# A change to a kernel

A Trainium2 kernel in raw Bass. Each change is traced through the code before it is run; then its result is given, and at the end why.

## The inputs

From the reference program:

~~~python
D_MODEL = 1024
BATCH = 1
SEQ = 512
DEPTH = 1
DEC_BATCH = 8
DEC_SEQ = 4
PAST_LEN = 4096
PAGE_SIZE = 128
D_CONV = D_MODEL
CONV_WIDTH = 31
CONV_BUF = CONV_WIDTH - 1
M_HEADS = 4
D_M = 2 * D_MODEL
DV = D_M // M_HEADS
DK = DV // 2
D_QK = M_HEADS * DK
D_FF = 4 * D_MODEL
CHUNK = 128
EPS = 1e-6
FGATE_BIAS_INIT = 3.0
IN_SIZES = (D_CONV, D_CONV, D_QK, D_QK, D_M, D_M, M_HEADS, M_HEADS, D_MODEL, D_MODEL)
D_IN = sum(IN_SIZES)
kernel_name = "conformer_mlstm_gated_hybrid_step"
_drawn_inputs = setup_inputs
def setup_inputs(seed: int = 0) -> dict:
    key = jax.random.key(seed)
    ks = jax.random.split(key, 32)
    nrm = jax.random.normal
    f32 = jnp.float32
    x_prompt = nrm(ks[0], (BATCH, SEQ, D_MODEL), f32)
    x_sample = nrm(ks[1], (DEC_BATCH, DEC_SEQ, D_MODEL), f32)
    state_conv = nrm(ks[2], (DEPTH, DEC_BATCH, CONV_BUF, D_CONV), f32)
    state_C = 0.1 * nrm(ks[3], (DEPTH, DEC_BATCH, M_HEADS, DV, DK), f32)
    state_n = 0.5 * nrm(ks[4], (DEPTH, DEC_BATCH, M_HEADS, DK), f32)
    state_m = nrm(ks[5], (DEPTH, DEC_BATCH, M_HEADS), f32)
    def gain(k, n):
        return 1.0 + 0.05 * nrm(k, (DEPTH, n), f32)
    f_start = sum(IN_SIZES[:7])
    b_in = 0.02 * nrm(ks[8], (DEPTH, D_IN), f32)
    b_in = b_in.at[:, f_start:f_start + M_HEADS].add(FGATE_BIAS_INIT)
    return {
        "x_prompt": x_prompt,
        "x_sample": x_sample,
        "state_conv": state_conv,
        "state_C": state_C,
        "state_n": state_n,
        "state_m": state_m,
        "g_pre_mix": gain(ks[6], D_MODEL),
        "w_in": nrm(ks[7], (DEPTH, D_MODEL, D_IN), f32) * D_MODEL ** -0.5,
        "b_in": b_in,
        "w_dw": nrm(ks[9], (DEPTH, CONV_WIDTH, D_CONV), f32) * CONV_WIDTH ** -0.5,
        "b_dw": 0.02 * nrm(ks[10], (DEPTH, D_CONV), f32),
        "g_cln": gain(ks[11], D_CONV),
        "b_cln": 0.02 * nrm(ks[12], (DEPTH, D_CONV), f32),
        "w_conv_out": nrm(ks[13], (DEPTH, D_CONV, D_MODEL), f32) * D_CONV ** -0.5,
        "g_mh": gain(ks[14], D_M),
        "w_m_out": nrm(ks[15], (DEPTH, D_M, D_MODEL), f32) * D_M ** -0.5,
        "w_o": nrm(ks[16], (DEPTH, D_MODEL, D_MODEL), f32) * D_MODEL ** -0.5,
        "g_post_mix": gain(ks[17], D_MODEL),
        "g_pre_ff": gain(ks[18], D_MODEL),
        "w_ff1": nrm(ks[19], (DEPTH, D_MODEL, D_FF), f32) * D_MODEL ** -0.5,
        "b_ff1": 0.02 * nrm(ks[20], (DEPTH, D_FF), f32),
        "w_ff2": nrm(ks[21], (DEPTH, D_FF, D_MODEL), f32) * D_FF ** -0.5,
        "b_ff2": 0.02 * nrm(ks[22], (DEPTH, D_MODEL), f32),
        "g_post_ff": gain(ks[23], D_MODEL),
    }
def setup_inputs(seed=0):
    import zlib
    import numpy as np
    out = dict(_drawn_inputs(seed))
    spreads = {}
    factors = {'b_cln': 5.042, 'b_ff1': 4.228, 'b_ff2': 6.01}
    for name, (base, spread) in spreads.items():
        noise = np.random.default_rng([zlib.crc32(name.encode()), seed]).standard_normal(out[name].shape)
        drawn = base * np.exp(spread * noise) if base else spread * noise
        out[name] = __import__('jax').numpy.asarray(drawn.astype(out[name].dtype))
    for name, factor in factors.items():
        out[name] = (out[name] * factor).astype(out[name].dtype)
    return out
~~~

## The kernel

This version passes the check below. Parts that the changes do not touch are left out, as marked.

~~~python
import concourse.bass as bass
from concourse import mybir
from contextlib import ExitStack
P = 128
D_MODEL = 1024
KT = D_MODEL // P
SEQ = 512
DEC_B, DEC_T = 8, 4
NS = DEC_B * DEC_T
TT = SEQ + NS
FRONT = 256
BACK = TT - FRONT
PARTS = ((0, FRONT), (FRONT, TT))
WIDTH = 31
# ... lines 15 to 17 left out
HEADS = 4
DV, DK = 512, 256
VT, QT = DV // P, DK // P
ST = SEQ // P
# ... lines 22 to 50 left out
for _name, _n in (("b_ug", 8), ("b_ua", 8), ("b_q", 8), ("b_k", 8), ("b_o", 16), ("b_gc", 8), ("b_gm", 8),
                  ("b_dw", 8), ("g_cln", 8), ("b_cln", 8), ("g_pre_mix", 8), ("g_mh", 16), ("g_post_mix", 8),
                  ("g_pre_ff", 8), ("b_ff1", 32), ("b_ff2", 8), ("g_post_ff", 8)):
    COLS[_name] = _at
    _at += _n
N_COLS = _at
R_NEGM, R_M, R_WINTER, R_WK, R_DEC = 0, TT, 2 * TT, 2 * TT + NS, 2 * TT + 2 * NS
N_ROW = R_DEC + DEC_B
PT_AT = [0, 512, 896, 1152]
N_PT = 1280
ORDER = [0, 2, 4, 6, 1, 3, 5, 7]
# ... lines 62 to 70 stand in the diff
    def loop(self, i, per):
        self.start, self.per, self.off = self.n, per, i * per
    def leave(self, turns):
        assert self.n - self.start == self.per, (self.n - self.start, self.per)
        self.n, self.off = self.start + self.per * turns, 0
    def add(self):
        self.n += 1
        return self.off + self.n
def hybrid_layer(nc, xT, wstream, w_gates, cols, b_gates, b_v, w_dw, hist, c_in, n_in, m_in,
# ... lines 80 to 86 left out
    with ctx:
# ... lines 88 to 104 left out
        ones = at("ones", [P, P], f32)
# ... lines 106 to 111 left out
        npn = at("npn", [P, HEADS, QT], f32)
        eps = at("eps", [P, 1], f32)
        warm = at("warm", [P, 1], f32)
        acol = at("acol", [P, ST + 1, HEADS], f32)
        wkcol = at("wkcol", [NS, HEADS], f32)
        mcol = at("mcol", [P, HEADS], f32)
# ... lines 118 to 137 left out
        vtok = at("vtok", [P, ST + 1, DV], f32)
        pt = at("pt", [P, N_PT], f32)
        kw = at("kw", [P, ST, DK], f32)
        hs0 = cursor[0]
        hs = at("hs", [P, DV], f32)
        kwh = at("kwh", [NS, DK], f32r, hs0)
        kwl = at("kwl", [NS, DK], f32, hs0 + DK * 4)
        qT = at("qT", [P, QT, TT], f32)
        kT = at("kT", [P, QT, TT], f32)
        hb = at("hb", [P, N_ROW], f32)
# ... lines 148 to 153 left out
        sqacc = at("sqacc", [P, SEQ], f32)
        rden = at("rden", [P, SEQ], f32)
        qm = at("qm", [P, QT, DEC_B * NS], f32)
        qn = at("qn", [P, QT, P], f32)
        pts = at("pts", [NS, P], f32)
        nd = at("nd", [P, QT, DEC_B], f32)
        kr = at("kr", [P, QT, DEC_B], f32)
        kws = at("kws", [NS, DK], f32, cursor[0])
# ... lines 162 to 165 left out
        sst = at("sst", [P, 8], f32)
        accp = at("accp", [P, 2, SEQ], f32)
        kn = at("kn", [P, QT, NS], f32, cursor[0])
        accs = at("accs", [P, 2, NS], f32)
# ... lines 170 to 193 left out
        psum = [ctx.enter_context(nc.psum_tensor(f"product{s}", [P, 2, 512], f32)) for s in range(2)]
        side = ctx.enter_context(nc.psum_tensor("side", [P, 4, 512], f32))
# ... lines 196 to 199 left out
        def sem(name):
            return ctx.enter_context(nc.semaphore(name))
        x_in = [sem(f"x_in{s}") for s in range(KT // 2)]
        const_in, gate_in, hist_in = sem("const_in"), sem("gate_in"), sem("hist_in")
        raw_in = [sem(f"raw_in{s}") for s in range(2)]
        hb_in, bv_in, x2_in = sem("hb_in"), sem("bv_in"), sem("x2_in")
        c_loaded = [sem(f"c_loaded{s}") for s in range(C_RING)]
        c_saved = [sem(f"c_saved{s}") for s in range(C_RING)]
        rows_out, conv_saved, cst_saved, small_saved, out_saved = (sem(n) for n in (
            "rows_out", "conv_saved", "cst_saved", "small_saved", "out_saved"))
        hi_done, lo_done, chunk_done = sem("hi_done"), sem("lo_done"), sem("chunk_done")
        ready = [sem(f"ready{s}") for s in range(2)]
        drained = [sem(f"drained{s}") for s in range(2)]
        pool_step, dve_step, ex_ready = sem("pool_step"), sem("dve_step"), sem("ex_ready")
        sq_ready, sq_added, stat_ready = sem("sq_ready"), sem("sq_added"), sem("stat_ready")
        ms_ready, root_ready, table_in = sem("ms_ready"), sem("root_ready"), sem("table_in")
        asmp_ready = sem("asmp_ready")
        tile_ready, opnd_hi, opnd_lo = sem("tile_ready"), sem("opnd_hi"), sem("opnd_lo")
        gw_hi, gw_lo, gates_ready, fx_ready, ln_ready, rex_ready, rex_done, rows_ready, rowT_ready, rowT_used = (
            sem(n) for n in ("gw_hi", "gw_lo", "gates_ready", "fx_ready", "ln_ready", "rex_ready", "rex_done",
                             "rows_ready", "rowT_ready", "rowT_used"))
        u_done, head_done = sem("u_done"), sem("head_done")
        kt_ready, kt_used = sem("kt_ready"), sem("kt_used")
        st_ready, w_diag, w_ready, pt_ready = sem("st_ready"), sem("w_diag"), sem("w_ready"), sem("pt_ready")
# ... lines 224 to 229 stand in the diff
            "hsq_ready", "hsum_ready", "ss_ready", "var_ready", "std_ready"))
        kl_ready, kst_ready = sem("kl_ready"), sem("kst_ready")
        np_ready, np_used, nn_ready = sem("np_ready"), sem("np_used"), sem("nn_ready")
        conv_ready, mean_ready, xc_ready, cn_ready, csg_ready = (sem(n) for n in (
            "conv_ready", "mean_ready", "xc_ready", "cn_ready", "csg_ready"))
        mem_hi, mem_lo, mixed, y_scaled = sem("mem_hi"), sem("mem_lo"), sem("mixed"), sem("y_scaled")
        x1_ready = [sem(f"x1_ready{s}") for s in range(2)]
        hidsq_ready, hid_hi, hid_lo = sem("hidsq_ready"), sem("hid_hi"), sem("hid_lo")
        out_ready = [sem(f"out_ready{s}") for s in range(2)]
        block = ctx.enter_context(nc.Block())
        def c(name, j):
            return col[:, bass.ds(COLS[name] + j, 1)]
        def tile(buf, j, lo=0, n=TT):
            return buf[:, bass.ds(j, 1), lo:lo + n]
# ... lines 244 to 250 left out
        def wait_drained(eng, h, name):
            n = USES.index(name)
            eng.wait_ge(drained[n % 2], USES_HEAD * h + (S_HEAD + n // 2 + 1))
        def spread(ap):
            return bass.AP(ap.tensor, ap.offset, [ap.ap[0], [APART, QUAD], [1, NS // QUAD]])
        def by_quad(ap):
            return ap.rearrange("p (j c) -> p j c", j=QUAD)
        def own_columns(ap):
            return bass.AP(ap.tensor, ap.offset, [ap.ap[0], [NS + DEC_T, DEC_B], [1, DEC_T]])
        def apart(eng):
            eng.nop(nofuse=True)
# ... lines 262 to 400 left out
        def _(act):
# ... lines 402 to 449 left out
            def glu(i, after={}):
                for k in range(4):
                    hi(i, 4, k + 3)
                    if k % 2 == 0:
                        j = 2 * i + k // 2
                        act.wait_ge(chunk_done, 4 * i + k + 1)
                        if k > 0:
                            act.wait_ge(drained[1], j)
                        act.activation(sg[:, :].rearrange("p (a t) -> p a t", a=1), slot(0), ACT.Sigmoid,
                                       bias=c("b_ug", j)).then_inc(drained[0], 1)
                    for step in after.get(k, ()):
                        step()
                act.wait_ge(drained[1], 2 * i + 2)
# ... lines 463 to 468 left out
            for s in range(ST + 1):
                n = P if s < ST else NS
                act.activation(acol[0:n, s, :], side[0:n, 3, 4 * s:4 * s + 4], ACT.Copy).then_inc(rowT_used, 1)
            act.activation(wkcol[:, :], side[0:NS, 3, 20:24], ACT.Copy).then_inc(rowT_used, 1)
            for j in range(QUAD):
                act.activation(mcol[NS * j:NS * (j + 1), :], side[0:NS, 3, 24:28], ACT.Exp, scale=-1.0).then_inc(rowT_used, 1)
            act.wait_ge(const_in, 48)
            act.wait_ge(pool_step, 22)
            with act.Fori(0, HEADS) as h:
                def use(name):
                    return wait_filled(act, h, name)
                def was_drained(name):
                    wait_drained(act, h, name)
                def split(k):
                    hi(h, PERHEAD, C_HEAD + k)
# ... lines 484 to 486 left out
                act.activation(hb[:, R_M:R_M + SEQ], hb[:, R_M:R_M + SEQ], ACT.Exp, scale=-1.0).then_inc(expm_ready, 1)
                act.wait_ge(rowT_used, ST + 6)
                act.activation(wkp[:, :], acol[:, 0:ST, bass.ds(h, 1)].rearrange("p s a -> p (s a)"), ACT.Exp,
                               bias=hb[:, R_NEGM + SEQ - 1:R_NEGM + SEQ]).then_inc(wkp_ready, 1)
                for s in range(ST - 1):
                    act.activation(pt[:, PT_AT[s] + P:PT_AT[s] + SEQ - P * s], hb[:, R_NEGM + P * (s + 1):R_NEGM + SEQ],
                                   ACT.Exp, bias=acol[:, s, bass.ds(h, 1)]).then_inc(w_ready, 1)
                split(5)
                s = use("k0")
                act.activation(kT[:, 0:1, :], slot(s), ACT.Identity, bias=c("b_k", 2 * h)).then_inc(drained[s], 1)
                split(6)
                split(7)
                s = use("k1")
                act.activation(kT[:, 1:2, :], slot(s), ACT.Identity, bias=c("b_k", 2 * h + 1)).then_inc(drained[s], 1)
                act.wait_ge(w_diag, 5 * h + 5)
                apart(act)
                for s in range(ST):
                    d = pt[:, PT_AT[s]:PT_AT[s] + P]
# ... lines 505 to 510 stand in the diff
                act.wait_ge(kl_ready, h + 1)
                apart(act)
                for q in range(3):
                    part = kwl[:, :] if q == 2 else kwh[:, :].bitcast(f32)
                    for n, b in enumerate(ORDER):
                        act.activation(kst[NS * q:NS * (q + 1), n, :], part, ACT.Copy, scale=own[:, b:b + 1]).then_inc(kst_ready, 1)
                act.wait_ge(wkp_ready, h + 1)
                for half in range(2):
                    act.wait_ge(kt_ready, 2 * h + (half + 1))
                    for q in (2 * half, 2 * half + 1):
                        act.activation(kw[:, q, :], side[:, half, DK * (q % 2):DK * (q % 2 + 1)], ACT.Copy,
                                       scale=wkp[:, q:q + 1]).then_inc(kt_used, 1)
                split(8)
                was_drained("v4")
# ... lines 525 to 546 stand in the diff
                        act.wait_ge(hsum_ready, 3 * h + 1)
# ... lines 548 to 565 stand in the diff
                act.wait_ge(c_saved[s], 16 * (DEC_B // C_RING) * HEADS)
            with act.Fori(0, KT // 4) as i:
                for k in range(4):
                    hi(i, 4, C_GATE + k + 3)
                    j = 4 * i + k
                    act.wait_ge(chunk_done, 4 * i + (C_GATE + k + 1))
                    act.activation(tile(sgm, j), slot(k % 2), ACT.Sigmoid, bias=c("b_gm", j)).then_inc(drained[k % 2], 1)
# ... lines 573 to 575 left out
            with act.Fori(0, KT // 4) as i:
                for k in range(4):
# ... lines 578 to 581 left out
                    act.activation(fr[:, k % 2:k % 2 + 1, :], tile(u, j), ACT.Sigmoid, bias=c("b_cln", j)).then_inc(csg_ready, 1)
                    act.wait_ge(tile_ready, KT + j + 1)
                    apart(act)
                    act.activation(tile(bhi, j), tile(u, j), ACT.Copy).then_inc(opnd_hi, 1)
                    act.wait_ge(chunk_done, 4 * i + (C_GATE + KT + k + 1))
                    act.activation(tile(yc, j), slot(k % 2), ACT.Sigmoid, bias=c("b_gc", j)).then_inc(drained[k % 2], 1)
            with act.Fori(0, KT // 4) as i:
                for k in range(4):
# ... lines 590 to 593 left out
                    for q in range(2):
                        act.activation(tile(mhi, 8 * i + 2 * k + q), tile(hm, 8 * i + 2 * k + q), ACT.Copy).then_inc(mem_hi, 1)
            with act.Fori(0, KT // 2) as i:
                for k in range(4):
                    hi(i, 4, C_MEM + k + 3)
                    if k % 2 == 1:
# ... lines 600 to 602 left out
                        act.activation(tile(bhi, j), tile(yc, j), ACT.Copy).then_inc(opnd_hi, 1)
            with act.Fori(0, KT // 4) as i:
                for k in range(4):
# ... lines 606 to 608 left out
                    act.activation(tile(y, j), slot(k % 2), ACT.Copy).then_inc(drained[k % 2], 1)
                    act.wait_ge(drained[k % 2], 2 * i + (S_OUT + k // 2 + 1))
# ... lines 611 to 648 left out
        def _(dve):
            V = nc.vector
            st = Steps()
            def mark(ins):
                ins.then_inc(dve_step, 1)
                return st.add()
# ... lines 655 to 720 left out
            def gate_max():
                dve.wait_ge(dve_step, st.n)
                n = mark(V.tensor_tensor(row["a"][:, :], row["ig"][:, :], row["B"][:, :], ALU.subtract))
                dve.wait_ge(dve_step, n)
                mark(V.tensor_tensor_scan(row["M"][:, 0:SEQ], row["a"][:, 0:SEQ], row["a"][:, 0:SEQ], 0.0, ALU.max, ALU.max))
                n = mark(V.tensor_tensor(seq("M")[:, :, 0], seq("a")[:, :, 0], m0[:, :], ALU.max))
                for t in range(1, DEC_T):
                    dve.wait_ge(dve_step, n)
                    n = mark(V.tensor_tensor(seq("M")[:, :, t], seq("M")[:, :, t - 1], seq("a")[:, :, t], ALU.max))
                dve.wait_ge(dve_step, n)
            def gate_rows():
                dve.wait_ge(dve_step, st.n)
# ... lines 733 to 741 left out
            def gate_done():
                dve.wait_ge(rex_done, 1)
                dve.wait_ge(dve_step, st.n)
# ... lines 745 to 750 left out
            dve.wait_ge(rowT_used, ST + 6)
# ... lines 752 to 754 left out
            dve.wait_ge(drained[1], KT)
            dve.wait_ge(pool_step, 22)
            with dve.Fori(0, HEADS) as h:
                st.loop(h, DVE_PER_HEAD)
                hh = bass.ds(h, 1)
                def use(name):
                    return wait_filled(dve, h, name)
                def was_drained(name):
                    wait_drained(dve, h, name)
                def split(k):
                    lo(h, PERHEAD, C_HEAD + k)
                def taps(first, last):
                    for tap in range(first, last):
                        for q in range(2):
                            w = wdw[:, bass.ds(2 * h + q, 1), tap].rearrange("p a -> p (a)")
                            src = tile(u, 2 * h + q, tap, SEQ)
                            sum_ = accp[:, q:q + 1, :]
                            if tap == 0:
                                ins = V.tensor_scalar(sum_, src, w, c("b_dw", 2 * h + q), ALU.mult, ALU.add)
# ... lines 774 to 780 stand in the diff
                    w = wdw[:, bass.ds(2 * h + q, 1), :].rearrange("p (a b) w -> p a b w", a=1)
                    return mark(V.tensor_tensor(swin[:, :, :, :], windows, w.broadcast_to([P, DEC_B, DEC_T, WIDTH]), ALU.mult))
                def sample_sum(q, n):
                    dve.wait_ge(dve_step, n)
                    return mark(V.tensor_reduce(accs[:, q, :].rearrange("p (b t) -> p b t", t=DEC_T), swin[:, :, :, :], X, ALU.add))
                conv_at = [0] * 2
                split(3)
                s = use("q0")
                V.tensor_scalar(qT[:, 0:1, :], slot(s), c("b_q", 2 * h), DK ** -0.5, ALU.add, ALU.mult).then_inc(drained[s], 1)
                taps(0, 2)
                split(4)
                s = use("q1")
                V.tensor_scalar(qT[:, 1:2, :], slot(s), c("b_q", 2 * h + 1), DK ** -0.5, ALU.add, ALU.mult).then_inc(drained[s], 1)
                dve.wait_ge(hb_in, 16 * h + 16)
                for s in range(ST):
                    V.tensor_tensor(pt[:, PT_AT[s]:PT_AT[s] + P], hb[:, R_NEGM + P * s:R_NEGM + P * (s + 1)], causal[:, :],
                                    ALU.add).then_inc(w_diag, 1)
                V.tensor_tensor(spread(pts[:, :]), by_quad(hb[0:NS, R_NEGM + SEQ:R_NEGM + TT]),
                                by_quad(causal_s[:, :, :].rearrange("s b t -> s (b t)")), ALU.add).then_inc(w_diag, 1)
# ... lines 800 to 802 left out
                for kk in range(QT):
                    V.tensor_tensor(qd[kk], qT[:, kk, SEQ:TT].rearrange("p (b t) -> p b t", t=DEC_T),
                                    hb[:, R_WINTER:R_WK].rearrange("p (b t) -> p b t", t=DEC_T), ALU.mult).then_inc(ops_ready, 1)
                split(5)
                dve.wait_ge(ops_ready, 5 * h + 2)
                for kk in range(QT):
                    old = nold[:, hh, kk, :].rearrange("p a (j i c) -> p (a j) i c", j=QUAD, c=1)
                    V.tensor_tensor(spread(qn[:, kk, :]).rearrange("p j (i t) -> p j i t", t=DEC_T),
                                    qd[kk].rearrange("p (j i) t -> p j i t", j=QUAD),
                                    old.broadcast_to([P, QUAD, DEC_B // QUAD, DEC_T]), ALU.mult).then_inc(ops_ready, 1)
# ... lines 813 to 821 left out
                dve.wait_ge(dve_step, n)
                for kk in range(QT):
                    n = mark(V.tensor_reduce(kr[:, kk, :], kn[:, kk, :].rearrange("p (b t) -> p b t", t=DEC_T), X, ALU.add))
                dve.wait_ge(dve_step, n)
                for kk in range(QT):
                    V.tensor_tensor(nnew[:, hh, kk, :].rearrange("p a b -> p (a b)"), nd[:, kk, :], kr[:, kk, :], ALU.add).then_inc(nn_ready, 1)
                taps(4, 5)
                dve.wait_ge(bv_in, 16 * h + 16)
                for s_ in range(ST + 1):
                    s = use(f"v{s_}")
                    if s_ < ST:
                        V.tensor_tensor(vtok[:, s_, :], psum[s][:, 0, :], bv[:, :], ALU.add).then_inc(drained[s], 1)
                    else:
                        n = mark(V.tensor_tensor(vtok[0:NS, ST, :], psum[s][0:NS, 0, :], bv[0:NS, :], ALU.add))
# ... lines 836 to 845 stand in the diff
                        if s_ == 3:
                            dve.wait_ge(dve_step, sums_at)
                        n = sample_products(s_ - 2)
                        taps(*V_TAPS[s_])
                        sums_at = sample_sum(s_ - 2, n)
# ... lines 851 to 869 stand in the diff
                    b = ORDER[n]
                    V.scalar_tensor_tensor(crg[:, n % C_RING, :, :], crg[:, n % C_RING, :, :], hb[:, R_DEC + b:R_DEC + b + 1],
# ... lines 872 to 894 stand in the diff
                    s = use(f"pv{k}")
                    if k >= 2:
                        dve.wait_ge(hsq_ready, VT * h + (k - 1))
                    V.tensor_tensor(hr[:, k % 2, :], psum[s][:, 0, :], rden[:, :], ALU.mult).then_inc(drained[s], 1)
                    was_drained(f"pv{k}")
                    d = tile(hm, 4 * h + k, 0, SEQ)
                    n = mark(V.tensor_tensor(d, d, hr[:, k % 2:k % 2 + 1, :], ALU.mult))
                    if k >= 1:
                        dve.wait_ge(hsq_ready, VT * h + (k + 1))
# ... lines 904 to 925 stand in the diff
                    ins = V.scalar_tensor_tensor(d, d, c("g_mh", 4 * h + k), sqacc[:, :].rearrange("p (a t) -> p a t", a=1), ALU.mult, ALU.mult)
                    if k < VT - 1:
# ... lines 928 to 939 stand in the diff
            dve.wait_ge(dve_step, n)
            dve.wait_ge(conv_ready, 1)
            with dve.Fori(0, KT // 4) as i:
                for k in range(4):
                    lo(i, 4, C_GATE + k + 3)
                    j = 4 * i + k
                    V.tensor_tensor(tile(u, j, 0, TT), tile(u, j, 0, TT), mu[:, :].rearrange("p (a t) -> p a t", a=1),
# ... lines 947 to 949 left out
            with dve.Fori(0, KT // 4) as i:
                for k in range(4):
                    j = 4 * i + k
                    V.scalar_tensor_tensor(tile(u, j), tile(u, j), c("g_cln", j), rst3, ALU.mult, ALU.mult).then_inc(cn_ready, 1)
                    lo(i, 4, C_GATE + KT + k + 3)
                    dve.wait_ge(csg_ready, j + 1)
                    V.scalar_tensor_tensor(tile(u, j), tile(u, j), c("b_cln", j), fr[:, k % 2:k % 2 + 1, :], ALU.add, ALU.mult).then_inc(tile_ready, 1)
                    dve.wait_ge(opnd_hi, KT + j + 1)
                    V.tensor_tensor(tile(blo, j), tile(u, j), tile(bhi, j).bitcast(f32), ALU.subtract).then_inc(opnd_lo, 1)
            with dve.Fori(0, KT // 4) as i:
                for k in range(4):
# ... lines 961 to 967 left out
                    V.tensor_tensor(tile(yc, j), slot(k % 2), tile(yc, j), ALU.mult).then_inc(drained[k % 2], 1)
            with dve.Fori(0, KT // 2) as i:
                for k in range(4):
                    lo(i, 4, C_MEM + k + 3)
                    if k % 2 == 1:
                        s, j = k // 2, 2 * i + k // 2
                        dve.wait_ge(chunk_done, 4 * i + (C_MEM + k + 1))
                        V.tensor_tensor(fr[:, s:s + 1, :], slot(s), tile(sgm, j), ALU.mult).then_inc(drained[s], 1)
                        dve.wait_ge(drained[s], i + (S_MEM + 1))
                        V.tensor_tensor(tile(yc, j), tile(yc, j), fr[:, s:s + 1, :], ALU.add).then_inc(mixed, 1)
# ... lines 978 to 981 left out
            dve.wait_ge(dve_step, n)
            with dve.Fori(0, KT // 4) as i:
                for k in range(4):
# ... lines 985 to 987 left out
                    V.tensor_tensor(sqs[:, :], sqs[:, :], fr[:, k % 2, :], ALU.add).then_inc(sq_added, 1)
            dve.wait_ge(root_ready, 3)
            def scaled(gain, j):
                V.scalar_tensor_tensor(tile(y, j), tile(y, j), c(gain, j), rst3, ALU.mult, ALU.mult).then_inc(y_scaled, 1)
# ... lines 992 to 1039 left out
        def _(pe):
            def mm(out, lhsT, rhs, start, stop, check=False):
                return pe.matmul(out, lhsT, rhs, start=start, stop=stop, skip_group_check=check)
# ... lines 1043 to 1100 left out
            for s in range(ST + 1):
                n_ = P if s < ST else NS
                pe.transpose(side[0:n_, 3, 4 * s:4 * s + 4], row["a"][:, P * s:P * s + n_], ident[0:4, 0:4])
            pe.transpose(side[0:NS, 3, 20:24], rout[:, R_WK:R_DEC], ident[0:4, 0:4])
            pe.transpose(side[0:NS, 3, 24:28], rout[:, R_M + SEQ:R_M + TT], ident[0:4, 0:4]).then_inc(rowT_ready, 1)
            pe.wait_ge(asmp_ready, 2)
            pe.wait_ge(pool_step, 22)
            with pe.Fori(0, HEADS) as h:
                def use(name):
                    n = USES.index(name)
                    free(n % 2, USES_HEAD * h + (S_HEAD + n // 2))
                    return n % 2
                def was_drained(name):
                    wait_drained(pe, h, name)
                def chunk(name, k):
                    w = ring(h, PERHEAD, C_HEAD + k)
                    s = use(name)
                    product(s, w, ahi, alo).then_inc(chunk_done, 1)
                for k, name in enumerate(("q0", "q1", "k0", "k1")):
                    chunk(name, k)
                def values(q, chunks):
                    s = USES.index(f"v{q}") % 2
                    n = 0
                    for kt in range(KT):
                        for a, b in ((whi, ahi), (whi, alo), (wlo, ahi)):
                            ins = mm(psum[s][:, 0, P * chunks.start:P * chunks.stop].rearrange("p (c m) -> p c m", m=P),
# ... lines 1127 to 1132 stand in the diff
                        ring(h, PERHEAD, C_HEAD + 4 + k)
                    ins = values(0, places)
                ins.then_inc(ready[s], 1)
                was_drained("k1")
                s = use("kts")
                for kk in range(QT):
                    ins = pe.transpose(psum[s][0:NS, 0, P * kk:P * (kk + 1)], kT[:, kk, SEQ:TT], ident[:, :])
# ... lines 1140 to 1142 left out
                apart(pe)
                for half in range(2):
                    for q in range(2):
                        for kk in range(QT):
                            t = P * (2 * half + q)
                            ins = pe.transpose(side[:, half, DK * q + P * kk:DK * q + P * (kk + 1)], kT[:, kk, t:t + P], ident[:, :])
                    ins.then_inc(kt_ready, 1)
# ... lines 1150 to 1155 stand in the diff
                    for a in (whi, wlo):
# ... lines 1157 to 1171 stand in the diff
                        pe.wait_ge(c_loaded[n % C_RING], 16 * (DEC_B // C_RING) * h + 16 * (n // C_RING + 1))
                    for kk in range(QT):
                        for j in range(QUAD):
# ... lines 1175 to 1181 stand in the diff
                    for kk in range(QT):
                        ins = mm(psum[s][:, kk, :], kst[:, n, P * kk:P * (kk + 1)], vst[:, :], True, True)
                    ins.then_inc(ready[s], 1)
                def weighted(k):
                    s = use(f"pv{k}")
                    for q in range(ST):
                        ins = mm(psum[s][:, 0, P * q:SEQ], vtok[:, q, P * k:P * (k + 1)], pt[:, PT_AT[q]:PT_AT[q] + SEQ - P * q],
                                 q == 0, q == ST - 1)
                    ins.then_inc(ready[s], 1)
                def new_state(half):
                    s = use(("cc01", "cc23")[half])
                    for r in range(2):
                        for q in range(ST):
# ... lines 1195 to 1242 stand in the diff
                product(k % 2, w, xhi, xlo, arrive=arrive).then_inc(chunk_done, 1)
            for k in range(4):
                alternate(0, k, C_GATE, S_GATE, ahi, alo)
                if k == 1:
                    pe.wait_ge(conv_ready, 1)
                    for j in range(KT):
                        for g in range(2):
                            ins = mm(piece(side[:, 2:4, :], g), ones[:, :], u[:, j, slice(*PARTS[g])], j == 0, j == KT - 1)
# ... lines 1251 to 1334 left out
    ins = dict(
        xT=tokens.T.reshape(KT, P, TT).transpose(1, 0, 2), wstream=wstream, w_gates=w_gates, cols=cols, b_gates=b_gates,
        b_v=bi[o_v:o_o].reshape(HEADS, DV), w_dw=arr(w_dw)[0].T.reshape(KT, P, WIDTH).transpose(1, 0, 2),
        hist=arr(state_conv)[0].transpose(2, 0, 1).reshape(KT, P, DEC_B, HIST).transpose(1, 0, 2, 3),
        c_in=arr(state_C)[0].transpose(1, 0, 3, 2).reshape(HEADS * DEC_B, QT, P, DV).transpose(0, 2, 1, 3),
        n_in=arr(state_n)[0].reshape(DEC_B, HEADS, QT, P).transpose(3, 1, 2, 0),
# ... lines 1341 to 1361 left out
~~~

## The check

Each version is built for the chip and then run in the instruction-level simulator with its race detector on. The run must end, and the outputs must be finite and agree with the reference within bounds. A version can fail by a data race, a semaphore race, a deadlock, NaN or inf, wrong values, a read of memory that it has not written, or a refusal by the build. The simulator fills memory that was never written with NaN and refuses most reads of bytes that still belong to an earlier tile. The race detector takes semaphore waits and drains, with what follows from them, as order. Queue order serves between TensorE's matmuls and transposes, except in the row-tile case below; on another engine it does not order a compute instruction's write after an earlier compute instruction's read, whatever the distance. It also counts as data races, when nothing orders them, two engines on one PSUM bank and 32-partition quadrant, reads included; two matmuls from different row tiles of one tiling mode into one bank and quadrant; and two Pool instructions in which different Q7 cores both read or both write the same 16 partitions, the cores being counted from each operand's start partition. A wait on an engine's compute instruction covers its earlier compute instructions. Most reads of SBUF or PSUM bytes last written under another tensor's name are refused, padding included.

## Change 1, to the kernel above

~~~diff
--- before.py
+++ after.py
@@ -62,9 +62,10 @@
 QUAD = 4
 APART = NS + NS // QUAD
 ST_AT = [(0, 0), (1, 0), (2, 0), (1, 384), (2, 256)]
-V_TAPS = [(5, 8), (8, 11), (11, 13), (13, 15)]
-O_TAPS = [(17, 18), (18, 20), (20, 24), (24, 27)]
-DVE_PER_HEAD = 88
+V_TAPS = [(5, 8), (8, 11), (11, 13), (13, 13)]
+O_TAPS = [(16, 18), (18, 18), (18, 21), (21, 24)]
+PV_TAPS = [(24, 24), (24, 26), (26, 26), (26, 28)]
+DVE_PER_HEAD = 81
 class Steps:
     def __init__(self):
         self.n, self.off = 0, 0
@@ -224,6 +225,7 @@
         expm_ready, wkp_ready, vs_hi, vs_all, kh_ready, ops_ready = (sem(n) for n in (
             "expm_ready", "wkp_ready", "vs_hi", "vs_all", "kh_ready", "ops_ready"))
         den_ready, den_abs, sden_ready, sden_abs = sem("den_ready"), sem("den_abs"), sem("sden_ready"), sem("sden_abs")
+        srec_ready, conv_sum, conv_copied = sem("srec_ready"), sem("conv_sum"), sem("conv_copied")
         snum_ready, hs_ready, hs_sq, hs_var, hs_std, hs_norm, hst_ready, hst_used = (sem(n) for n in (
             "snum_ready", "hs_ready", "hs_sq", "hs_var", "hs_std", "hs_norm", "hst_ready", "hst_used"))
         hsq_ready, hsum_ready, ss_ready, var_ready, std_ready = (sem(n) for n in (
@@ -505,6 +507,9 @@
                     act.activation(d, d, ACT.Exp, bias=acol[:, s, bass.ds(h, 1)]).then_inc(w_ready, 1)
                 d = spread(pts[:, :])
                 act.activation(d, d, ACT.Exp, bias=acol[0:NS, ST, bass.ds(h, 1)]).then_inc(w_ready, 1)
+                act.wait_ge(bv_in, 16 * h + 16)
+                s = use("kts")
+                act.activation(kws[:, :], psum[s][0:NS, 0, 0:DK], ACT.Copy, scale=wkcol[:, bass.ds(h, 1)]).then_inc(drained[s], 1)
                 was_drained("kts")
                 act.activation(kwh[:, :], kws[:, :], ACT.Copy).then_inc(kh_ready, 1)
                 act.wait_ge(kh_ready, h + 1)
@@ -525,22 +530,36 @@
                 act.activation(vst[0:NS, :], vtok[0:NS, ST, :], ACT.Copy).then_inc(vs_hi, 1)
                 act.activation(vst[64:96, :], vtok[0:NS, ST, :], ACT.Copy).then_inc(vs_all, 1)
                 split(9)
+                act.wait_ge(den_ready, h + 1)
+                act.activation(rden[:, :], side[:, 0, :], ACT.Abs).then_inc(den_abs, 1)
+                act.wait_ge(sden_ready, h + 1)
+                act.activation(sst[:, 0:1], side[:, 2, 0:1], ACT.Abs).then_inc(sden_abs, 1)
                 split(10)
                 for k in range(VT):
-                    split(11 + k)
+                    if k == 0:
+                        act.activation(warm[:, :], eps[:, :], ACT.Sigmoid).then_inc(table_in, 1)
                     s = use(f"o{k}")
                     act.activation(tile(hm, 4 * h + k), slot(s), ACT.Sigmoid, bias=c("b_o", 4 * h + k)).then_inc(drained[s], 1)
-                    if k == 0:
-                        act.wait_ge(den_ready, h + 1)
-                        act.activation(rden[:, :], side[:, 0, :], ACT.Abs).then_inc(den_abs, 1)
-                        act.wait_ge(sden_ready, h + 1)
-                        act.activation(sst[:, 0:1], side[:, 2, 0:1], ACT.Abs).then_inc(sden_abs, 1)
+                    split(11 + k)
+                act.preload_act_table_set("natural_log_exp_and_others")
+                act.wait_ge(snum_ready, h + 1)
+                act.wait_ge(srec_ready, h + 1)
+                apart(act)
+                act.activation(hs[:, :], side[:, 3, :], ACT.Copy, scale=sst[:, 1:2]).then_inc(hs_ready, 1)
                 act.wait_ge(hs_ready, h + 1)
                 act.activation(hsq[:, :], hs[:, :], ACT.Square, accum_out=sst[:, 2:3]).then_inc(hs_sq, 1)
+                act.wait_ge(hs_sq, h + 1)
+                act.activation(sst[:, 3:4], sst[:, 2:3], ACT.Ln, bias=eps[:, :], scale=1.0 / DV).then_inc(hs_var, 1)
+                act.wait_ge(hs_var, h + 1)
+                act.activation(sst[:, 4:5], sst[:, 3:4], ACT.Exp, scale=-0.5).then_inc(hs_std, 1)
+                act.wait_ge(hs_std, h + 1)
+                act.activation(hs[:, :], hs[:, :], ACT.Copy, scale=sst[:, 4:5]).then_inc(hs_norm, 1)
                 def state_out(half):
                     s = use(("cc01", "cc23")[half])
                     act.activation(cst[:, 2 * half:2 * half + 2, :].rearrange("p a k -> p (a k)"), psum[s][:, 0, :],
                                    ACT.Copy).then_inc(drained[s], 1)
+                act.wait_ge(np_ready, h + 1)
+                act.activation(npn[:, bass.ds(h, 1), :], side[:, 2:3, P:P + QT], ACT.Copy).then_inc(np_used, 1)
                 for k in range(VT):
                     was_drained(f"pv{k}")
                     if k == 3:
@@ -548,18 +567,18 @@
                     dst = sqacc[:, :] if k == 0 else sqh[:, k % 2, :]
                     act.activation(dst, hr[:, k % 2, :], ACT.Square).then_inc(hsq_ready, 1)
                     if k == 1:
-                        act.wait_ge(hs_sq, h + 1)
                         state_out(0)
-                act.activation(sst[:, 3:4], sst[:, 2:3], ACT.Ln, bias=eps[:, :], scale=1.0 / DV).then_inc(hs_var, 1)
-                act.wait_ge(hs_var, h + 1)
-                act.activation(sst[:, 4:5], sst[:, 3:4], ACT.Exp, scale=-0.5).then_inc(hs_std, 1)
-                act.wait_ge(np_ready, h + 1)
-                act.activation(npn[:, bass.ds(h, 1), :], side[:, 2:3, P:P + QT], ACT.Copy).then_inc(np_used, 1)
                 state_out(1)
                 act.wait_ge(ss_ready, h + 1)
                 act.activation(sqacc[:, :], side[:, 1, :], ACT.Ln, bias=eps[:, :], scale=1.0 / DV).then_inc(var_ready, 1)
                 act.wait_ge(var_ready, h + 1)
                 act.activation(sqacc[:, :], sqacc[:, :], ACT.Exp, scale=-0.5).then_inc(std_ready, 1)
+                act.wait_ge(conv_saved, 16 * 2 * KT)
+                act.wait_ge(conv_sum, 2 * h + 2)
+                apart(act)
+                for q in range(2):
+                    act.activation(tile(u, 2 * h + q, 0, SEQ), accp[:, q:q + 1, :], ACT.Copy).then_inc(conv_copied, 1)
+                    act.activation(tile(u, 2 * h + q, SEQ, NS), accs[:, q:q + 1, :], ACT.Identity, bias=c("b_dw", 2 * h + q)).then_inc(conv_copied, 1)
             act.wait_ge(head_done, HEADS)
             act.wait_ge(cst_saved, 16 * HEADS)
             for s in range(C_RING):
@@ -774,7 +793,10 @@
                             else:
                                 dve.wait_ge(dve_step, conv_at[q])
                                 ins = V.scalar_tensor_tensor(sum_, src, w, sum_, ALU.mult, ALU.add)
-                            conv_at[q] = mark(ins)
+                            if tap == WIDTH - 1:
+                                ins.then_inc(conv_sum, 1)
+                            else:
+                                conv_at[q] = mark(ins)
                 def sample_products(q):
                     rows = tile(u, 2 * h + q, HIST + SEQ, DEC_B * SROW)
                     windows = bass.AP(rows.tensor, rows.offset, [rows.ap[0], [SROW, DEC_B], [1, DEC_T], [1, WIDTH]])
@@ -836,10 +858,20 @@
                         dve.wait_ge(dve_step, n)
                         V.tensor_tensor(vtok[0:NS, ST, :], psum[s][NS:2 * NS, 0, :], vtok[0:NS, ST, :], ALU.add).then_inc(drained[s], 1)
                     if s_ == 0:
-                        s = use("kts")
-                        V.tensor_scalar(kws[:, :], psum[s][0:NS, 0, 0:DK], wkcol[:, hh], None, ALU.mult).then_inc(drained[s], 1)
                         dve.wait_ge(kh_ready, h + 1)
                         V.tensor_tensor(kwl[:, :], kws[:, :], kwh[:, :].bitcast(f32), ALU.subtract).then_inc(kl_ready, 1)
+                    if s_ == 3:
+                        dve.wait_ge(st_ready, 5 * h + 5)
+                        for q in range(ST + 1):
+                            dve.wait_ge(w_ready, 8 * h + ST + q)
+                            bank, at_ = ST_AT[q]
+                            if q < ST:
+                                w_ = SEQ - P * q
+                                d = pt[:, PT_AT[q]:PT_AT[q] + w_]
+                                V.tensor_tensor(d, d, side[:, bank, at_:at_ + w_], ALU.mult).then_inc(pt_ready, 1)
+                            else:
+                                d = spread(pts[:, :])
+                                V.tensor_tensor(d, d, by_quad(side[0:NS, bank, at_:at_ + NS]), ALU.mult).then_inc(pt_ready, 1)
                     if s_ < 2:
                         taps(*V_TAPS[s_])
                     elif s_ < ST:
@@ -851,19 +883,14 @@
                 split(8)
                 dve.wait_ge(vs_hi, h + 1)
                 V.tensor_tensor(vst[NS:2 * NS, :], vtok[0:NS, ST, :], vst[0:NS, :].bitcast(f32), ALU.subtract).then_inc(ops_ready, 1)
-                taps(15, 17)
-                dve.wait_ge(st_ready, 5 * h + 5)
-                for s in range(ST + 1):
-                    dve.wait_ge(w_ready, 8 * h + ST + s)
-                    bank, at_ = ST_AT[s]
-                    if s < ST:
-                        w_ = SEQ - P * s
-                        d = pt[:, PT_AT[s]:PT_AT[s] + w_]
-                        V.tensor_tensor(d, d, side[:, bank, at_:at_ + w_], ALU.mult).then_inc(pt_ready, 1)
-                    else:
-                        d = spread(pts[:, :])
-                        V.tensor_tensor(d, d, by_quad(side[0:NS, bank, at_:at_ + NS]), ALU.mult).then_inc(pt_ready, 1)
                 split(9)
+                taps(13, 14)
+                dve.wait_ge(den_abs, h + 1)
+                dve.wait_ge(expm_ready, h + 1)
+                rd = mark(V.tensor_tensor(rden[:, :], rden[:, :], hb[:, R_M:R_M + SEQ], ALU.max))
+                dve.wait_ge(sden_abs, h + 1)
+                sd = mark(V.tensor_tensor(sst[:, 0:1], sst[:, 0:1], mcol[:, hh], ALU.max))
+                taps(14, 16)
                 split(10)
                 def update(n):
                     s = use(f"cu{n}")
@@ -872,23 +899,15 @@
                                            psum[s][:, :, :], ALU.mult, ALU.add).then_inc(drained[s], 1)
                 for k in range(VT):
                     split(11 + k)
-                    if k == 0:
-                        dve.wait_ge(den_abs, h + 1)
-                        dve.wait_ge(expm_ready, h + 1)
-                        rd = mark(V.tensor_tensor(rden[:, :], rden[:, :], hb[:, R_M:R_M + SEQ], ALU.max))
-                        dve.wait_ge(sden_abs, h + 1)
-                        sd = mark(V.tensor_tensor(sst[:, 0:1], sst[:, 0:1], mcol[:, hh], ALU.max))
                     if k < 2:
                         update(2 * k)
                         update(2 * k + 1)
-                    taps(*O_TAPS[k])
                     if k == 1:
                         dve.wait_ge(dve_step, sd)
+                        V.reciprocal(sst[:, 1:2], sst[:, 0:1]).then_inc(srec_ready, 1)
+                        dve.wait_ge(dve_step, rd)
                         rd = mark(V.reciprocal(rden[:, :], rden[:, :]))
-                        sd = mark(V.reciprocal(sst[:, 1:2], sst[:, 0:1]))
-                dve.wait_ge(snum_ready, h + 1)
-                dve.wait_ge(dve_step, sd)
-                V.tensor_scalar(hs[:, :], side[:, 3, :], sst[:, 1:2], None, ALU.mult).then_inc(hs_ready, 1)
+                    taps(*O_TAPS[k])
                 dve.wait_ge(dve_step, rd)
                 for k in range(VT):
                     update(4 + k)
@@ -904,22 +923,16 @@
                         if k >= 2:
                             dve.wait_ge(hsum_ready, 3 * h + (k - 1))
                         V.tensor_tensor(sqacc[:, :], sqacc[:, :], sqh[:, k % 2, :], ALU.add).then_inc(hsum_ready, 1)
-                dve.wait_ge(hs_std, h + 1)
-                V.tensor_scalar(hs[:, :], hs[:, :], sst[:, 4:5], None, ALU.mult).then_inc(hs_norm, 1)
-                taps(27, WIDTH)
-                dve.wait_ge(conv_saved, 16 * 2 * KT)
-                dve.wait_ge(dve_step, conv_at[1])
-                apart(dve)
-                for q in range(2):
-                    mark(V.tensor_copy(tile(u, 2 * h + q, 0, SEQ), accp[:, q:q + 1, :]))
-                    m = mark(V.tensor_scalar(tile(u, 2 * h + q, SEQ, NS), accs[:, q:q + 1, :], c("b_dw", 2 * h + q), None, ALU.add))
+                    taps(*PV_TAPS[k])
+                taps(28, WIDTH - 1)
+                taps(WIDTH - 1, WIDTH)
                 dve.wait_ge(hst_ready, h + 1)
                 for k in range(VT):
                     d = tile(hm, 4 * h + k, SEQ, NS)
                     V.scalar_tensor_tensor(d, side[:, 3:4, NS * k:NS * (k + 1)], c("g_mh", 4 * h + k), d, ALU.mult,
                                            ALU.mult).then_inc(hst_used, 1)
                 dve.wait_ge(std_ready, h + 1)
-                dve.wait_ge(dve_step, m)
+                dve.wait_ge(dve_step, n)
                 apart(dve)
                 for k in range(VT):
                     d = tile(hm, 4 * h + k, 0, SEQ)
@@ -928,12 +941,14 @@
                         mark(ins)
                     else:
                         ins.then_inc(head_done, 1)
+                dve.wait_ge(conv_copied, 4 * h + 4)
             st.leave(HEADS)
             dve.wait_ge(head_done, HEADS)
             dve.wait_ge(cst_saved, 16 * HEADS)
             for s in range(C_RING):
                 dve.wait_ge(c_saved[s], 16 * (DEC_B // C_RING) * HEADS)
             dve.wait_ge(dve_step, st.n)
+            dve.wait_ge(conv_copied, 4 * HEADS)
             V.memset(sqs[:, :], 0.0).then_inc(conv_ready, 1)
             dve.wait_ge(mean_ready, 1)
             n = mark(V.tensor_scalar(mu[:, :], across(side[:, 2:4, :]), 1.0 / D_MODEL, None, ALU.mult))
@@ -1127,6 +1142,16 @@
                                      b[:, kt, P * q:P * (q + 1)], a[:, chunks.start:chunks.stop, kt, :], n == 0, n == 3 * KT - 1)
                             n += 1
                     return ins
+                def scores():
+                    pe.wait_ge(kt_used, ST * h + ST)
+                    apart(pe)
+                    for q in range(ST + 1):
+                        bank, at_ = ST_AT[q]
+                        n_, w_ = (P, SEQ - P * q) if q < ST else (NS, NS)
+                        for kk in range(QT):
+                            ins = mm(side[0:n_, bank, at_:at_ + w_], kT[:, kk, P * q:P * q + n_], qT[:, kk, P * q:P * q + w_],
+                                     kk == 0, kk == QT - 1)
+                        ins.then_inc(st_ready, 1)
                 s = use("v0")
                 for places in (range(0, 2), range(2, 4)):
                     for k in places:
@@ -1150,6 +1175,8 @@
                 for q in range(1, ST):
                     s = use(f"v{q}")
                     values(q, range(4)).then_inc(ready[s], 1)
+                    if q == 2:
+                        scores()
                 s = use("v4")
                 for kt in range(KT):
                     both = asmp[:, kt, :, :].rearrange("p a t -> p (a t)")
@@ -1157,15 +1184,6 @@
                         ins = mm(psum[s][0:2 * NS, 0, :].rearrange("p (c m) -> p c m", m=P), both, a[:, :, kt, :],
                                  kt == 0 and a is whi, kt == KT - 1 and a is wlo)
                 ins.then_inc(chunk_done, 4)
-                pe.wait_ge(kt_used, ST * h + ST)
-                apart(pe)
-                for q in range(ST + 1):
-                    bank, at_ = ST_AT[q]
-                    n_, w_ = (P, SEQ - P * q) if q < ST else (NS, NS)
-                    for kk in range(QT):
-                        ins = mm(side[0:n_, bank, at_:at_ + w_], kT[:, kk, P * q:P * q + n_], qT[:, kk, P * q:P * q + w_],
-                                 kk == 0, kk == QT - 1)
-                    ins.then_inc(st_ready, 1)
                 def readout(i):
                     for j in range(QUAD):
                         n = QUAD * i + j
@@ -1175,7 +1193,7 @@
                             n = QUAD * i + j
                             b = ORDER[n]
                             ins = mm(side[NS * j:NS * (j + 1), 3, :], qm[:, kk, NS * b:NS * (b + 1)], crg[:, n % C_RING, kk, :],
-                                     False, i == 1 and kk == QT - 1)
+                                     i == 0 and kk == 0, i == 1 and kk == QT - 1)
                     return ins
                 def outer(n):
                     s = use(f"cu{n}")
@@ -1195,48 +1213,51 @@
                             v = P * (2 * half + r)
                             ins = mm(psum[s][:, 0, DK * r:DK * (r + 1)], vtok[:, q, v:v + P], kw[:, q, :], q == 0, q == ST - 1)
                     ins.then_inc(ready[s], 1)
-                for k in range(VT):
-                    chunk(f"o{k}", 8 + k)
-                    if k == 0:
-                        pe.wait_ge(pt_ready, 5 * h + 5)
-                        pe.wait_ge(ops_ready, 5 * h + 5)
-                        pe.wait_ge(kst_ready, 3 * DEC_B * (h + 1))
-                        for q in range(ST):
-                            ins = mm(side[:, 0, P * q:SEQ], ones[:, :], pt[:, PT_AT[q]:PT_AT[q] + SEQ - P * q], q == 0, q == ST - 1)
-                        ins.then_inc(den_ready, 1)
-                        mm(side[:, 2, 0:1], pts[:, :], ones[0:NS, 0:1], True, False)
-                        for kk in range(QT):
-                            ins = mm(side[:, 2, 0:1], qn[:, kk, :], ones[:, 0:1], False, kk == QT - 1)
-                        ins.then_inc(sden_ready, 1)
-                        mm(side[:, 3, :], pts[:, :], vtok[0:NS, ST, :], True, False)
-                        readout(0)
-                    if k < 2:
-                        pe.wait_ge(vs_all, h + 1)
-                        outer(2 * k)
-                        outer(2 * k + 1)
+                pe.wait_ge(pt_ready, 5 * h + 5)
+                for q in range(ST):
+                    ins = mm(side[:, 0, P * q:SEQ], ones[:, :], pt[:, PT_AT[q]:PT_AT[q] + SEQ - P * q], q == 0, q == ST - 1)
+                ins.then_inc(den_ready, 1)
+                pe.wait_ge(ops_ready, 5 * h + 4)
+                mm(side[:, 2, 0:1], pts[:, :], ones[0:NS, 0:1], True, False)
+                for kk in range(QT):
+                    ins = mm(side[:, 2, 0:1], qn[:, kk, :], ones[:, 0:1], False, kk == QT - 1)
+                ins.then_inc(sden_ready, 1)
+                chunk("o0", 8)
+                readout(0)
+                pe.wait_ge(ops_ready, 5 * h + 5)
+                pe.wait_ge(vs_all, h + 1)
+                pe.wait_ge(kst_ready, 3 * DEC_B * (h + 1))
+                outer(0)
+                outer(1)
+                mm(side[:, 3, :], pts[:, :], vtok[0:NS, ST, :], False, False)
+                chunk("o1", 9)
+                outer(2)
+                outer(3)
+                pe.wait_ge(sden_abs, h + 1)
+                for kk in range(QT):
+                    for q in range(ST):
+                        ins = mm(side[:, 2, P + kk:P + kk + 1], kw[:, q, P * kk:P * (kk + 1)], ones[:, 0:1], q == 0, q == ST - 1)
+                ins.then_inc(np_ready, 1)
+                chunk("o2", 10)
+                chunk("o3", 11)
                 readout(1).then_inc(snum_ready, 1)
                 outer(4)
                 weighted(0)
                 outer(5)
                 weighted(1)
                 new_state(0)
-                outer(6)
-                weighted(2)
-                outer(7)
-                weighted(3)
-                pe.wait_ge(sden_abs, h + 1)
-                for kk in range(QT):
-                    for q in range(ST):
-                        ins = mm(side[:, 2, P + kk:P + kk + 1], kw[:, q, P * kk:P * (kk + 1)], ones[:, 0:1], q == 0, q == ST - 1)
-                ins.then_inc(np_ready, 1)
-                new_state(1)
-                pe.wait_ge(hsum_ready, 3 * h + 3)
-                mm(side[:, 1, :], ones[:, :], sqacc[:, :], True, True).then_inc(ss_ready, 1)
                 pe.wait_ge(hs_norm, h + 1)
                 apart(pe)
                 for k in range(VT):
                     ins = mm(side[:, 3, NS * k:NS * (k + 1)], hs[:, P * k:P * (k + 1)], sel[:, :], True, True)
                 ins.then_inc(hst_ready, 1)
+                outer(6)
+                weighted(2)
+                outer(7)
+                weighted(3)
+                new_state(1)
+                pe.wait_ge(hsum_ready, 3 * h + 3)
+                mm(side[:, 1, :], ones[:, :], sqacc[:, :], True, True).then_inc(ss_ready, 1)
             def alternate(i, k, c0, s0, xhi, xlo, arrive=None):
                 w = ring(i, 4, c0 + k)
                 free(k % 2, 2 * i + (s0 + k // 2))
~~~

### Trace

1. Hunks in order.
   - Constants: tap ranges are re-cut and `DVE_PER_HEAD` goes 88 to 81.
   - Semaphores: `srec_ready`, `conv_sum` and `conv_copied` are new.
   - ACT: it takes over `kws` (from the `kts` product), both steps on `hs`, and the copies from `accp`/`accs` to `u`. The `rden` and `sst` Abs move ahead of `split(10)`, `warm` and a table preload are added, and `npn` moves up.
   - DVE: the score products (`pt`, `pts`) move into `s_ == 3`, the max steps move before `split(10)`, and tap 30 increments `conv_sum`.
   - PE: `scores()` runs after v2, and `readout(0)` now opens bank 3 with the `pts` product added later. The `np` and `hst` products move up.

2. Do the taps still cover 0..30 once each? The printed calls give 4; 5-7, 8-10, 11-12, none; 13; 14-15; 16-17, none, 18-20, 21-23; none, 24-25, none, 26-27; 28-29; 30. Taps 0-1 are printed and 2-3 fall in unseen unchanged lines. Nothing is doubled or lost.

3. `leave` asserts the step count. Old marks, taps 2-3 included: 62 taps, 2 products, 2 sums, 2 `kr`, 1 v4, 4 max/reciprocal, 4 pv, 4 conv copies, 3 final, which is 84. So 4 more are unseen. New: 60 + 2 + 2 + 2 + 1 + 3 + 4 + 0 + 3 + 4 = 81, which equals the constant.

4. Slot order on PE. The new sequence is o0, cu0, cu1, o1, cu2, cu3, o2, o3, cu4, pv0, cu5, pv1, cc01, cu6, pv2, cu7, pv3, cc23, the same as before. `scores()` uses only `side`. The drain of `kts` moves to ACT and stays a single increment, so `drained[1]` keeps its totals.

5. `kws` on ACT. The `wkcol` operand was written by ACT and `act.wait_ge(rowT_used, ST + 6)` = 10 covers 5 + 1 + 4 increments. The write is followed by `was_drained("kts")` before `kwh` reads it. DVE reads `kws` after `kh_ready`. `kws` overlays bytes of tensors in unprinted lines. Previous-head DVE accesses are covered by `w_diag` at 5h+5, and a DMA is presumably why `bv_in` is waited, the same wait that stood before the DVE write. What the DMA queue orders there is not printed.

6. Scores early. `pe.wait_ge(kt_used, 4h + 4)` protects banks 0 and 1 from ACT's reads. Does that wait close a cycle? ACT reaches `kw` after `kl_ready`, which DVE gives at `s_ == 0`; DVE needs only v0, `bv_in` and `kh_ready`. PE can fill v1 and v2 first, and DVE asks for `st_ready` only after v3, which PE issues after scores. No cycle. `qT` is complete because k1 needed q1's slot drained; `kT` is complete after `was_drained("k1")`. Bank 2 was last read by the previous head's `npn` copy, earlier on ACT than these `kt_used` increments.

7. `w_ready`: three off-diagonal, four diagonal, one sample. For q = 0 the wait is 8h+4, the first diagonal; for q = 4 it is 8h+8. Both are right. PE overwrites bank 0 only after `pt_ready` 5h+5, so DVE's reads of banks 0-2 have ended.

8. Bank 3. In `readout(0)` the kk = 0 matmul of each j starts its own quadrant. The Trainium skill's PSUM page says `first_mm` clears the bank over the quadrants written, so the four starts do not disturb one another. kk = 1 adds, the later 128-row `pts` product with `False, False` adds in all four quadrants, and `readout(1)` adds and stops. The sum is unchanged. K=128/M=32 and K=32/M=128 tiles are not two row tiles of one mode. The previous head's DVE `hst_used` reads precede this head's `pt_ready`.

9. Operands of these products: `ops_ready` 5h+4 covers both `qd` and both `qn` products; 5h+5 is the `vst` subtraction, which follows v4 on DVE, so `vtok[0:NS, ST]` is in place. `kst_ready` and `vs_all` are waited before `outer(0)`. `readout` keeps its `c_loaded` wait.

10. Does ACT's early wait on `den_ready` hang? It has done `split(9)` already. PE gives `den_ready` and `sden_ready` before `chunk("o0", 8)`, needing only `pt_ready` and ops 5h+4. DVE does `split(9)`, then waits `den_abs` and `sden_abs`, then `split(10)`. All advance.

11. `split(11)` now follows o0's sigmoid. DVE's lo of 11 waits for it, and PE needs chunk 11 only at o3. cu0 takes slot 1 after v4's drain; cu1 takes slot 0 after o0's drain by ACT; o1 needs cu0 drained by `update(0)`, which follows `split(11)`. For k = 1, `split(12)` comes after o1, then `update(2)` and `update(3)` free o2 and o3. k = 3: ACT's `split(14)` follows o3. No cycle.

12. The `sst` chain: Abs, `sden_abs`, max marked `sd`, wait `sd`, reciprocal into column 1, `srec_ready` h+1, then ACT's scale. `rden` reciprocal waits `rd`, its max. `hs` is written after `snum_ready`, and PE reached that after `kst_ready` 24(h+1), so ACT's reads of `kwh`/`kwl` under the same bytes are finished. Every later step waits: `hs_sq`, `hs_var`, `hs_std`. PE waits `hs_norm` before overwriting bank 3, by which time ACT has read it.

13. Does PE's wait for `hs_norm` before `outer(6)` block ACT? The ACT chain needs `snum_ready`, already given, and `np_ready`, given before o2. ACT then takes pv0, pv1 and cc01, all issued before that wait. `np` waits `sden_abs` before rewriting bank 2, and `kw` was covered by `kt_used`.

14. Convolution copy. Two `conv_sum` increments per head; ACT waits 2h+2, which covers DVE's earlier reads of `u` and the writes of `accp` and `accs`. `conv_saved` is waited still. Next head's taps rewrite `accp`, and `kn` overlays `accs`: DVE's `conv_copied` 4h+4 closes both, with four increments per head. `conv_ready` follows `conv_copied` 16, so PE's mean reads finished `u`.

15. The final scaling waits `n`, now the mark of pv3's multiply into `hm`, plus `std_ready`; `m` is gone with the copies.

16. `warm` gets a write per head with `table_in` increments. Successive writes are separated by many waits on later ACT instructions such as `hs_sq`. Whether another wait counts `table_in` is in left-out lines. `preload_act_table_set` touches no tensor named here.

17. Weighing: counts, slots, hazards and PSUM groups all close. The riskiest new access is ACT's reading of `accp`/`accs` beside DVE's next head, closed by `dve.wait_ge(conv_copied, 4 * h + 4)`; next is the reordered bank 3 group, closed by `i == 0 and kk == 0`. Remaining doubt lies in the unseen `kws` overlay and `table_in`. The forecast is a pass.

Verdict before the run: it passes the check (chance of passing: 80 in 100).

### Result

The version passed the check. It also gave the right result on a Trainium2 chip.

## Why change 1 passed

A near version failed with a data race:

~~~text
RaceCondition: Single-core race (core 0)
WRITE(kws_104) without proper synchronization with prior op READ(cst_106) that updates cst_saved to 16, but this WRITE only waited on cst_saved >= 0. The prior op is SDMA packets on SWDGE queue 0 (qPoolDynamic) engines 0,1,2,3,4,5,6,7,8,9,10,11,12,13,14,15 (#50 on engine 0).
[cut]
~~~

From that version to this one:

~~~diff
--- before.py
+++ after.py
@@ -508,4 +508,5 @@
                 d = spread(pts[:, :])
                 act.activation(d, d, ACT.Exp, bias=acol[0:NS, ST, bass.ds(h, 1)]).then_inc(w_ready, 1)
+                act.wait_ge(bv_in, 16 * h + 16)
                 s = use("kts")
                 act.activation(kws[:, :], psum[s][0:NS, 0, 0:DK], ACT.Copy, scale=wkcol[:, bass.ds(h, 1)]).then_inc(drained[s], 1)
~~~

The place most easily broken is the move of the `kws` write from DVE to ACT. `kws` is an overlay `at(..., cursor[0])`, and the near version's message names the conflict. Its write met a read of `cst` by a Pool-queue DMA that raises `cst_saved` to 16, while the writer was covered only for `cst_saved >= 0`.

The two versions differ in one line, `act.wait_ge(bv_in, 16 * h + 16)`, placed before the activation into `kws`. In the kernel before the change the DVE write stood after `dve.wait_ge(bv_in, 16 * h + 16)`, and that protected it. The moved write left that wait on DVE, so ACT needs its own.

How `bv_in` implies the `cst` store has ended is likely that the `bv` load is issued only after a wait on `cst_saved`; those lines are not printed. The rule comes from the message and from the Trainium skill's DMA page: a DMA's full completion count, or an order that follows from it, shows that it has finished with its bytes. ACT having written `cst` earlier does not show that the store has read it.

The other moved work keeps its waits: `srec_ready`, `conv_sum` and `conv_copied` carry the new crossings between DVE and ACT. The version also gave the right result on the chip.

The trace in hindsight. The forecast was right. Step 5 decided it: it singled out the `kws` overlay, guessed that a DMA is why `bv_in` is waited, and noted that the same wait stood before the DVE write. The near version confirms this and names the tensor as `cst`. Recounted: old marks with taps 2-3 84, 4 more unseen, new total 81; `w_ready` 8 per head; `ops_ready` 5; `conv_copied` 4 per head and 16 in all. Step 5 rested on left-out lines for the overlay and the DMA order, and step 16 left other counts of `table_in` open; the pass settles both for the check. Step 17 ranked `accp`/`accs` above `kws`, though the near run shows that `kws` is a real hazard.

To carry over. When a write into an overlaid buffer moves to another engine, list every wait that preceded it on the old engine, including one named for an unrelated load such as `bv_in`, and check that the new engine performs it, or a wait from which the same order follows, before the write, since it may be what orders the write after a DMA's read.
